# A change to a kernel

A Trainium2 kernel in raw Bass. Each change is traced through the code before it is run; then its result is given, and at the end why.

## The inputs

From the reference program:

~~~python
D_MODEL = 1024
BATCH = 1
SEQ = 2048
DEPTH = 2
DEC_BATCH = 8
DEC_SEQ = 1
PAST_LEN = 2048
PAGE_SIZE = 128
D_MIX = D_MODEL
A_HEADS = 8
A_KV_HEADS = 2
A_HEAD_DIM = 64
A_GROUP = A_HEADS // A_KV_HEADS
A_WIDTH = A_HEADS * A_HEAD_DIM
KV_WIDTH = A_KV_HEADS * A_HEAD_DIM
WINDOW = 128
BLOCK = 128
ROPE_THETA = 10000.0
B_WIDTH = D_MIX // 4
B_HEAD_DIM = 64
B_HEADS = B_WIDTH // B_HEAD_DIM
DECAY_LORA = 32
AAA_LORA = 32
B_SHIFT = 3 * B_WIDTH + DECAY_LORA + AAA_LORA
LNX_EPS = 1e-5 * 8 ** 2
C_WIDTH = D_MIX - A_WIDTH - B_WIDTH
C_BLOCKS = 4
C_BLOCK_DIM = C_WIDTH // C_BLOCKS
CONV_W = 4
LRU_C = 8.0
EPS = 1e-6
IN_SIZES = (A_WIDTH, KV_WIDTH, KV_WIDTH, A_WIDTH, B_SHIFT, B_WIDTH, C_WIDTH, C_WIDTH)
P_IN = sum(IN_SIZES)
IN_OFFSETS = tuple(int(o) for o in np.cumsum(IN_SIZES)[:-1])
B_OFFSETS = (B_WIDTH, 2 * B_WIDTH, 3 * B_WIDTH, 3 * B_WIDTH + DECAY_LORA)
kernel_name = "hymba_swa_rwkv7_rglru_step"
~~~

The reference program's inputs, by name, type and shape:

~~~text
x_prompt: float32 [1, 2048, 1024]
x_sample: float32 [8, 1, 1024]
c_prompt: float32 [1, 1024]
c_sample: float32 [8, 1024]
cache_swa_k: float32 [2, 8, 128, 2, 64]
cache_swa_v: float32 [2, 8, 128, 2, 64]
state_rwkv_shift: float32 [2, 8, 832]
state_rwkv_wkv: float32 [2, 8, 4, 64, 64]
state_lru_conv: float32 [2, 8, 3, 256]
state_lru_h: float32 [2, 8, 256]
norm_pre: float32 [2, 1024]
norm_post: float32 [2, 1024]
w_mod: float32 [2, 1024, 3072]
b_mod: float32 [2, 3072]
w_in: float32 [2, 1024, 2880]
w_out: float32 [2, 1024, 1024]
attn_sinks: float32 [2, 8]
rwkv_mu: float32 [2, 832]
rwkv_w0: float32 [2, 256]
rwkv_w_up: float32 [2, 32, 256]
rwkv_a0: float32 [2, 256]
rwkv_a_up: float32 [2, 32, 256]
rwkv_k_k: float32 [2, 256]
rwkv_k_a: float32 [2, 256]
rwkv_r_k: float32 [2, 4, 64]
rwkv_lnx_w: float32 [2, 256]
rwkv_lnx_b: float32 [2, 256]
lru_conv_w: float32 [2, 4, 256]
lru_conv_b: float32 [2, 256]
lru_gate_a_w: float32 [2, 4, 64, 64]
lru_gate_a_b: float32 [2, 256]
lru_gate_x_w: float32 [2, 4, 64, 64]
lru_gate_x_b: float32 [2, 256]
lru_lambda: float32 [2, 256]
~~~

## The kernel

This version passes the check below. Parts that the changes do not touch are left out, as marked.

~~~python
from contextlib import ExitStack
import numpy as np
import concourse.bass as bass
from concourse import mybir
ALU = mybir.AluOpType
ACT = mybir.ActivationFunctionType
F32 = mybir.dt.float32
BF16 = mybir.dt.bfloat16
AX_X = mybir.AxisListType.X
P = 128
D = 1024
KC = D // P
SEQ = 2048
NT = SEQ // P
DEPTH = 2
B = 8
HD = 64
HALF = HD // 2
HEADS = 8
KV = 2
CH = 64
NCH = P // CH
PAIRS = 2
U = PAIRS * NCH
LORA = 32
SHIFT = 832
PAST = 2048
SCALE = HD ** -0.5
EPS = 1e-6
LNX_EPS = 64e-5
LRU_C = 8.0
DECAY = float(np.exp(-0.5))
NEG = -1e30
PIN = 2880
C_R, C_K, C_V, C_WA, C_KA, C_Q, C_XC, C_VA, C_GB, C_GC, C_GA = (
    0, 256, 512, 768, 832, 960, 1472, 1728, 1856, 2112, 2368)
PRM = {}
# ... lines 38 to 41 left out
NPRM = sum(n for _, n in PRM.values())
CST = {}
for _name, _n in (("ident", 128), ("ones", 128), ("mst", 128), ("ms", 128), ("mit", 128), ("reset", 256)):
    CST[_name] = (sum(n for _, n in CST.values()), _n)
NCST = sum(n for _, n in CST.values())
DCST = {}
for _name, _n in (("perm", 128), ("stack", 64), ("rowb", 8), ("cos", 1), ("sin", 1)):
    DCST[_name] = (sum(n for _, n in DCST.values()), _n)
NDCST = sum(n for _, n in DCST.values())
def DONE(n):
    return n + 2
def BEFORE(n):
    return n + 1
def STEP(n, k, per):
    return n * per + (per + k)
class Link:
    def __init__(self, eng, sem, per):
        self.eng, self.sem, self.per, self.k, self.base = eng, sem, per, 0, 0
    def start(self, n):
        self.k, self.base = 0, n * self.per
    def __call__(self, ins):
        self.k += 1
        ins.then_inc(self.sem, 1)
        self.eng.wait_ge(self.sem, self.base + self.k)
    def end(self):
        assert self.k == self.per, (self.sem, self.k, self.per)
def over(ap, axis, count):
    v = ap.unsqueeze(axis)
    shape = list(v.shape)
    shape[axis] = count
    return v.to_broadcast(shape)
TILE_SEMS = """x_squared rms_root xn_ready xT_lo xT_hi hT_lo hT_hi
# ... lines 74 to 76 left out
 xv_mm xv_out xcT_mm xcb_ready conv_ready lru_mm gates_ready lru_exps lru_t lru_root h_ready yC_ready
 gbc_mm gbc_out gbcT_mm gates_T ga_mm ga_out
 rope_ready qT_mm kT_mm qT_ready kT_ready qbd
 s0_mm s1_mm neg0 neg1 es0 es1 exp0 exp1 pT0_mm pT1_mm pT0_act pT0_dve pT1_act pT1_dve pv_mm yA_tm yAT_mm yA_ready window_moved
 u_out y_mm y_sq y_root yn_ready ynT_mm yB_ready ytm_ready
 s_mm o0_mm o1_mm o_squared o_root o_ready""".split()
TILE_STEPS = {"inv_mm": 5, "inv_act": 5, "inv_dve": 4, "q_mm5": 5, "q_dve": 4, "rh_ready": 2, "rh_mm": 2, "u_mm": 2,
              "u_act": 2, "s_ready": 2}
ACT_SEMS = """rms_root hT_lo x_squared rk_out vwk_out pB_ready q_out xv_out tw_ready sgw_ready a_ready xcb_ready kknorm
 exps_ready gbc_out inv_act bt_out gates_T gates_ready lru_exps qT_ready kT_ready lru_root ga_out es0 es1 exp0 exp1
 u_act pT0_act pT1_act y_sq y_root yA_ready o_squared o_root""".split()
PE_SEMS = [k for k in TILE_SEMS + list(TILE_STEPS) if k.endswith("_mm") or k in ("xT_lo", "xT_hi", "q_mm5")]
DVE_SEMS = [k for k in TILE_SEMS + list(TILE_STEPS) if k not in PE_SEMS and k not in ACT_SEMS]
PE_STEPS = """ssq_mm proj_mm perm_mm lora_mm kk_mm lru_mm bonus_mm sa_mm vb_mm sr_mm s_mm mean_mm var_mm pt_mm pv_mm o_mm
 ossq_mm""".split()
ACT_STEPS = """root silu tw sig w kknorm gates lru_exps lru_root exp yroot oroot""".split()
DVE_STEPS = """sq ms h proj xs u kksq bonus_in skk vdiag bonus qrows s_new sr y neg ysq lru_t var pd h_new pt ys osq oms""".split()
SAMPLE_SEMS = ("pe", "act", "dve", "x_s", "in_small", "kv_in", "stored")
def AT(step, l):
    steps = next(x for x in (PE_STEPS, ACT_STEPS, DVE_STEPS) if step in x)
    return l * len(steps) + steps.index(step) + 1
DCHUNKS = [(128 * j, 128) for j in range(6)] + [(C_WA, 64), (C_KA, 128)] + [(C_Q + 128 * j, 128) for j in range(4)] + \
    [(C_XC, 128), (C_XC + 128, 128), (C_VA, 128), (C_GB, 128), (C_GB + 128, 128), (C_GC, 128), (C_GC + 128, 128)] + \
    [(C_GA + 128 * j, 128) for j in range(4)]
DGROUPS = ((C_R, 512, (0, 1, 2, 3)), (C_V, 448, (4, 5, 6, 7)), (C_Q, 512, (8, 9, 10, 11)), (C_XC, 384, (12, 13, 14)),
           (C_GB, 512, (15, 16, 17, 18)), (C_GA, 512, (19, 20, 21, 22)))
MODG = 3 * D // 512
ROWS = MODG + len(DGROUPS) + 2
DVE_X = 5
DVE_T, DVE_L, DVE_D, YVAR, OVAR = 38, 13, 49, 29, 36
def program(nc, d):
    with ExitStack() as ctx:
        def sb(name, shape, dt=F32):
            return ctx.enter_context(nc.sbuf_tensor(name, shape, dt))
        def sem(name):
            return ctx.enter_context(nc.semaphore(name))
# ... lines 113 to 138 left out
        RA = sb("RA", [P, 2048])
        RB = sb("RB", [P, 1024])
        small = sb("small", [P, 64])
        tw = sb("tw", [2 * LORA, P])
        W1 = sb("W1", [P, 4, 256])
# ... lines 144 to 150 left out
        G = sb("G", [P, 3, 512])
        Q = sb("Q", [P, U, CH])
        RH = sb("RH", [P, PAIRS, HD])
        Ub = sb("Ub", [P, PAIRS, HD])
        S = sb("S", [P, 2, PAIRS, HD])
# ... lines 156 to 159 left out
        xsT = sb("xsT", [P, KC, B])
        sgw, cum, cx, Em = (W1[:, k, :] for k in range(4))
        Ex = cx
        Nbd = W1[:, 0:2, :].rearrange("p a (b c) -> p (a b) c", c=P)
        NTbd = W1[:, 2:4, :].rearrange("p a (b c) -> p (a b) c", c=P)
        Qbd = NTbd
        av, kkv, kmod, tmp = (W2[:, k, :] for k in range(4))
        btk = W2[:, 0:2, :].rearrange("p a (b c) -> p (a b) c", c=P)
        ktk = W2[:, 2:4, :].rearrange("p a (b c) -> p (a b) c", c=P)
        ytm = W2[:, 0, :].rearrange("p (u v) -> p u v", v=HD)
        qT = stA[:, :].rearrange("p (c t) -> p c t", c=4)
        G2T, G3T, G4T = (G[:, k, :].rearrange("p (u c) -> p u c", c=P) for k in range(3))
        xr = G[:, 0:2, :].rearrange("p a b -> p (a b)")
# ... lines 173 to 177 left out
        PT = RB[:, :].rearrange("p (f s q) -> p f s q", f=2, q=P)
        rot = RB[:, 0:640]
        s = {k: sem("s_" + k) for k in TILE_SEMS + list(TILE_STEPS)}
        smp = {k: sem("d_" + k) for k in SAMPLE_SEMS}
        L = {k: sem("l_" + k) for k in (
            "const", "prm", "win", "wout", "wmod0", "wmod1", "wmod2", "mod_mm", "modT_mm", "row_mm", "row_out", "silu_c", "mod_out", "gpc", "gp_mm",
            "gp_out", "sp1", "sp2", "sp3", "cleared", "cast", "state", "x_in", "rope_in", "xr_in", "y_out",
            "dve_t", "dve_x", "act_t", "dve_l", "act_l", "zeros", "layer_end", "dve_d")}
        at = [0]
        def view(n, *shape):
            v = RA[:, at[0]:at[0] + n]
            at[0] += n
            if len(shape) == 2:
                v = v.rearrange("p (a b) -> p a b", b=shape[1])
            elif len(shape) == 3:
                v = v.rearrange("p (a b c) -> p a b c", b=shape[1], c=shape[2])
            return v
# ... lines 195 to 221 left out
        def dcon(name):
            o, n = DCST[name]
            return dcst[:, o:o + n]
        wmod = [v.rearrange("p (k c) -> p k c", c=P) for v in (RA[:, 0:1024], RA[:, 1024:2048], RB[:, :])]
        wmod_in = [L["wmod0"], L["wmod1"], L["wmod2"]]
        def par(name, rows=P):
            o, n = PRM[name]
            return prm[0:rows, o:o + n]
        def con(name):
            o, n = CST[name]
            return cst[:, o:o + n]
# ... lines 233 to 235 left out
        PS = {k: ctx.enter_context(nc.psum_tensor(k, [P, 512], F32))
              for k in ("G0", "G1", "M0", "M1", "M2", "M3", "M4", "M5")}
        G0, G1, M0, M1, M2, M3, M4, M5 = PS["G0"], PS["G1"], PS["M0"], PS["M1"], PS["M2"], PS["M3"], PS["M4"], PS["M5"]
# ... lines 239 to 241 left out
            sp.sem_inc(L["y_out"], 16)
            sp.sem_inc(L["state"], 16)
# ... lines 244 to 250 left out
                def rows(x, i):
                    return x[bass.ds(i * P, P), :]
                def load(i, n):
                    sp.dma_start(xa[:, :], rows(src, i)).then_inc(L["x_in"], 16)
                    sp.wait_ge(s["rope_ready"], BEFORE(n))
                    sp.dma_start(rope[:, :], d["rope"][i]).then_inc(L["rope_in"], 16)
                def residual_and_store(i, n):
                    sp.wait_ge(s["y_mm"], DONE(n))
                    sp.dma_start(xr, rows(src, i)).then_inc(L["xr_in"], 16)
                    sp.wait_ge(s["o_ready"], DONE(n))
                    sp.dma_start(rows(dst, i), ob).then_inc(L["y_out"], 16)
# ... lines 262 to 305 left out
        def _(pe):
# ... lines 307 to 309 left out
            def T(out, in_, rows=P):
                return nc.tensor.transpose(out, in_, ident[0:rows, 0:rows])
            def fill(out, col, width, ks):
                for k in ks:
                    last = mm(out[:, 0:width], hT[:, k, :], Win[:, k, col:col + width], start=k == 0, stop=k == KC - 1)
                return last
            with pe.Fori(0, DEPTH) as l:
                def to_channels(group, row, out, rows, chunks):
                    pe.wait_ge(L["row_out"], l * ROWS + (row + 1))
                    for start, width, column in chunks:
                        last = mm(out[0:width, column:column + rows], rowbuf[group % 2][0:rows, start:start + width],
                                  ident[0:rows, 0:rows], start=True, stop=True)
                    return last
                def mod_channels(g):
                    return to_channels(g, g, M0, 1 + B, [(P * j, P, 9 * (4 * g + j)) for j in range(4)])
# ... lines 325 to 344 left out
                def x_lo(m):
                    pe.wait_ge(s["xn_ready"], DONE(m))
                    pe.wait_ge(s["gbc_out"], BEFORE(m))
                    for k in range(4):
                        last = T(G0[:, P * k:P * k + P], xn[:, P * k:P * k + P])
                    last.then_inc(s["xT_lo"], 1)
                def x_hi(m):
                    pe.wait_ge(s["pT0_act"], BEFORE(m))
                    for k in range(4, 8):
                        last = T(M3[:, P * (k - 4):P * (k - 4) + P], xn[:, P * k:P * k + P])
                    last.then_inc(s["xT_hi"], 1)
                def fill_rk(m):
                    pe.wait_ge(s["hT_lo"], DONE(m))
                    pe.wait_ge(s["hT_hi"], DONE(m))
                    fill(G0, C_R, 512, range(KC)).then_inc(s["rk_mm"], 1)
                def fill_vwk(m):
                    pe.wait_ge(s["yA_tm"], BEFORE(m))
                    fill(G1, C_V, 448, range(KC)).then_inc(s["vwk_mm"], 1)
                def channels_rk(m):
                    pe.wait_ge(s["rk_out"], DONE(m))
                    pe.wait_ge(s["ytm_ready"], BEFORE(m))
                    for k in range(4):
                        last = T(M2[:, P * k:P * k + P], stA[:, P * k:P * k + P])
                    last.then_inc(s["rkT_mm"], 1)
                def channels_vw(m):
                    pe.wait_ge(s["vwk_out"], DONE(m))
                    pe.wait_ge(s["yB_ready"], BEFORE(m))
                    T(M3[:, 0:P], stB[:, 0:P])
                    T(M3[:, P:2 * P], stB[:, P:2 * P])
                    T(M3[0:64, 2 * P:3 * P], stB[:, 256:320]).then_inc(s["vwT_mm"], 1)
                def tile(n, ahead):
                    pe.wait_ge(s["xs_ready"], DONE(n))
                    pe.wait_ge(s["pT1_dve"], BEFORE(n))
                    T(M1[:, 0:P], xs[:, 4, :])
                    T(M1[:, P:2 * P], xs[:, 5, :]).then_inc(s["vbT_mm"], 1)
                    pe.wait_ge(s["tw_ready"], DONE(n))
                    pe.wait_ge(s["pT1_act"], BEFORE(n))
# ... lines 382 to 385 left out
                    pe.wait_ge(s["pB_ready"], DONE(n))
                    mm(M2[:, 0:256], ones, tmp, start=True, stop=True).then_inc(s["kksum_mm"], 1)
                    fill(G0, C_Q, 512, range(KC)).then_inc(s["q_mm"], 1)
                    fill(G1, C_XC, 384, range(KC)).then_inc(s["xv_mm"], 1)
                    pe.wait_ge(s["q_out"], DONE(n))
                    fill(G0, C_GB, 512, range(KC)).then_inc(s["gbc_mm"], 1)
                    pe.wait_ge(s["xv_out"], DONE(n))
                    pe.wait_ge(s["o_ready"], BEFORE(n))
# ... lines 394 to 396 left out
                    pe.wait_ge(s["kknorm"], DONE(n))
                    mm(M2[:, 256:512], ones, bonv[:, :], start=True, stop=True).then_inc(s["bonus_mm"], 1)
                    pe.wait_ge(s["bd_ready"], DONE(n))
                    pe.wait_ge(s["a_ready"], DONE(n))
                    pe.wait_ge(s["vst_ready"], DONE(n))
                    pe.wait_ge(s["s_ready"], STEP(n, 0, 2))
                    def gram(out, a, b):
                        for u in range(U):
                            last = mm(out[:, P * u:P * u + P], a[:, u, :], b[:, u, :], start=True, stop=True)
                        return last
                    gram(M0, bti, kap).then_inc(s["g1T_mm"], 1)
                    gram(M1, kap, bti).then_inc(s["g1_mm"], 1)
                    gram(M3, kti, kap).then_inc(s["g2T_mm"], 1)
                    pe.wait_ge(s["xcb_ready"], DONE(n))
                    gram(M4, bti, rti).then_inc(s["g3T_mm"], 1)
                    gram(M5, kti, rti).then_inc(s["g4T_mm"], 1)
                    pe.wait_ge(s["ntn_ready"], DONE(n))
                    def squares(level):
                        for u in range(U):
                            last = mm(M0[:, P * u:P * u + P], NTbd[:, u, :], Nbd[:, u, :], start=True, stop=True)
                        if level < 5:
                            for u in range(U):
                                last = mm(M1[:, P * u:P * u + P], Nbd[:, u, :], NTbd[:, u, :], start=True, stop=True)
                        last.then_inc(s["inv_mm"], 1)
                    def multiply(level):
                        pe.wait_ge(s["inv_act"], STEP(n, level, 5))
                        if level > 1:
                            pe.wait_ge(s["q_dve"], STEP(n, level - 1, 4))
                        for u in range(U):
                            last = mm(M2[:, CH * u:CH * u + CH], Nbd[:, u, :], Q[:, u, :], start=True, stop=True)
                        last.then_inc(s["q_mm5"], 1)
                    squares(1)
                    pe.wait_ge(s["g_ready"], DONE(n))
                    for u in range(U):
                        T(M3[:, P * u:P * u + P], bti[:, u, :])
                    for u in range(U):
                        last = T(M4[:, P * u:P * u + P], kti[:, u, :])
                    last.then_inc(s["btT_mm"], 1)
                    fill(G1, C_GA, 512, range(0, 2))
                    pe.wait_ge(s["bonus_out"], DONE(n))
                    multiply(1)
                    pe.wait_ge(s["inv_dve"], STEP(n, 1, 4))
                    squares(2)
                    pe.wait_ge(s["conv_ready"], DONE(n))
                    pe.wait_ge(s["bt_out"], DONE(n))
                    for k in range(4):
                        last = mm(M3[:, P * k:P * k + P], gatew[:, k, :], lu[:, k % 2, :], start=True, stop=True)
                    last.then_inc(s["lru_mm"], 1)
                    pe.wait_ge(s["gbc_out"], DONE(n))
                    for k in range(4):
                        last = T(M4[:, P * k:P * k + P], stA[:, P * k:P * k + P])
                    last.then_inc(s["gbcT_mm"], 1)
                    fill(G1, C_GA, 512, range(2, 4))
                    multiply(2)
                    pe.wait_ge(s["inv_dve"], STEP(n, 2, 4))
                    squares(3)
                    fill(G1, C_GA, 512, range(4, 6))
                    pe.wait_ge(s["rope_ready"], DONE(n))
                    pe.wait_ge(s["gates_ready"], DONE(n))
                    for k in range(4):
                        last = T(M3[:, P * k:P * k + P], qk[:, P * k:P * k + P])
                    last.then_inc(s["qT_mm"], 1)
                    pe.wait_ge(s["gates_T"], DONE(n))
                    T(M4[:, 0:P], qk[:, 512:640]).then_inc(s["kT_mm"], 1)
                    multiply(3)
                    pe.wait_ge(s["inv_dve"], STEP(n, 3, 4))
                    squares(4)
                    fill(G1, C_GA, 512, range(6, 8)).then_inc(s["ga_mm"], 1)
                    def scores(j, ma, mb):
                        for g, m in ((0, ma), (1, mb)):
                            mm(m[:, :].rearrange("p (c k) -> p c k", c=2), identb[:, :], over(mk[:, :], 1, 2),
                               start=True, stop=False, skip_group_check=True)
                            for c in range(2):
                                last = mm(m[:, 256 * c:256 * c + 256], qT[HD * g:HD * g + HD, 2 * j + c, :],
                                          kT[HD * g:HD * g + HD, :], start=False, stop=True, skip_group_check=True)
                        return last
                    multiply(4)
                    pe.wait_ge(s["inv_dve"], STEP(n, 4, 4))
                    squares(5)
                    pe.wait_ge(s["qT_ready"], DONE(n))
                    pe.wait_ge(s["kT_ready"], DONE(n))
                    scores(0, M3, M4).then_inc(s["s0_mm"], 1)
                    multiply(5)
                    def probs(j, ma, mb):
                        for f, m in ((0, ma), (1, mb)):
                            for k in range(4):
                                last = T(m[:, P * k:P * k + P], Pm[:, j, k, P * f:P * f + P])
                        return last
                    def values(j):
                        for k in range(4):
                            g = k % 2
                            for f in range(2):
                                last = mm(G1[:, HD * (4 * j + k):HD * (4 * j + k) + HD], PT[:, f, k, :],
                                          Vt[:, f, HD * g:HD * g + HD], start=f == 0, stop=f == 1)
                        return last
                    def right_side(m):
                        prev = S[:, m % 2]
                        for p in range(PAIRS):
                            u = NCH * p + m
                            mm(M5[:, HD * p:HD * p + HD], kap[:, u, :], prev[:, p, :], start=True, stop=False)
                            last = mm(M5[:, HD * p:HD * p + HD], G2T[:, u, :], Vst[:, u, :], start=False, stop=True)
                        last.then_inc(s["rh_mm"], 1)
                    def solve(m):
                        pe.wait_ge(s["rh_ready"], STEP(n, m + 1, 2))
                        for p in range(PAIRS):
                            u = NCH * p + m
                            last = mm(M5[:, P + HD * p:P + HD * p + HD], Qbd[:, u, :], RH[:, p, :], start=True, stop=True)
                        last.then_inc(s["u_mm"], 1)
                    def next_state(m):
                        prev = S[:, m % 2]
                        pe.wait_ge(s["u_act"], STEP(n, m + 1, 2))
                        for p in range(PAIRS):
                            u = NCH * p + m
                            o = M5[:, 256 + HD * p:256 + HD * p + HD]
                            mm(o, ident, prev[:, p, :], start=True, stop=False)
                            mm(o, btk[:, u, :], Ub[:, p, :], start=False, stop=False)
                            last = mm(o, ktk[:, u, :], Vst[:, u, :], start=False, stop=True)
                        return last
                    def outputs(m):
                        prev = S[:, m % 2]
                        for p in range(PAIRS):
                            u = NCH * p + m
                            o = M2[:, HD * u:HD * u + HD]
                            mm(o, rti[:, u, :], prev[:, p, :], start=True, stop=False)
                            mm(o, G3T[:, u, :], Ub[:, p, :], start=False, stop=False)
                            last = mm(o, G4T[:, u, :], Vst[:, u, :], start=False, stop=True)
                        return last
                    pe.wait_ge(L["zeros"], l + 1)
                    right_side(0)
                    scores(1, M0, M1).then_inc(s["s1_mm"], 1)
                    pe.wait_ge(s["qbd"], DONE(n))
                    solve(0)
# ... lines 529 to 532 left out
                    if ahead:
                        x_lo(n + 1)
                    pe.wait_ge(s["s_ready"], STEP(n, 1, 2))
                    right_side(1)
                    pe.wait_ge(s["pT0_act"], DONE(n))
# ... lines 538 to 567 left out
                    def project(h, o):
                        for k in range(KC):
                            last = mm(o[:, :], yT[:, k, :], Wout[:, k, 512 * h:512 * h + 512], start=k == 0,
                                      stop=k == KC - 1)
                        return last
# ... lines 573 to 594 left out
                def proj_channels(g):
                    first, _, chunks = DGROUPS[g]
                    return to_channels(g, MODG + g, M1, B, [(DCHUNKS[j][0] - first, DCHUNKS[j][1], B * j) for j in chunks])
# ... lines 598 to 664 left out
        def _(act):
            for name in ACT_SEMS:
                act.sem_inc(s[name], TILE_STEPS.get(name, 1))
            A = nc.scalar.activation
# ... lines 669 to 674 left out
            with act.Fori(0, DEPTH) as l:
# ... lines 676 to 694 left out
                def x_square(m):
                    act.wait_ge(L["x_in"], (m + 1) * 16)
                    act.wait_ge(s["rope_ready"], BEFORE(m))
                    A(RB[:, :], xa[:, :], ACT.Square, accum_out=small[:, 0:1]).then_inc(s["x_squared"], 1)
                def x_root(m):
                    act.wait_ge(L["dve_x"], m * DVE_X + 1)
                    A(small[:, 2:3], small[:, 1:2], ACT.Sqrt).then_inc(s["rms_root"], 1)
                def h_lo(m):
                    act.wait_ge(s["xT_lo"], DONE(m))
                    for k in range(4):
                        last = A(hT[:, k, :], G0[:, P * k:P * k + P], ACT.Identity, bias=mod[:, k, 0:1],
                                 scale=gs[:, k, 0:1])
                    last.then_inc(s["hT_lo"], 1)
                def copy_rk(m):
                    act.wait_ge(s["rk_mm"], DONE(m))
                    act.wait_ge(s["yAT_mm"], BEFORE(m))
                    A(stA[:, :], G0[:, :], ACT.Copy).then_inc(s["rk_out"], 1)
                def copy_vwk(m):
                    act.wait_ge(s["vwk_mm"], DONE(m))
                    act.wait_ge(s["yA_tm"], BEFORE(m))
                    A(stB[:, 0:320], G1[:, 0:320], ACT.Copy)
                    A(qk[:, 512:640], G1[:, 320:448], ACT.Copy).then_inc(s["vwk_out"], 1)
                def channels_rk(m):
                    act.wait_ge(s["rkT_mm"], DONE(m))
                    act.wait_ge(s["carried"], BEFORE(m))
                    A(pB[:, 0:4, 1:P + 1], M2[:, :].rearrange("p (c t) -> p c t", c=4), ACT.Copy)
                def channels_vw(m):
                    act.wait_ge(s["vwT_mm"], DONE(m))
                    A(pB[:, 4:6, 1:P + 1], M3[:, 0:256].rearrange("p (c t) -> p c t", c=2), ACT.Copy)
                    A(pB[0:64, 6, 1:P + 1], M3[0:64, 256:384], ACT.Copy).then_inc(s["pB_ready"], 1)
                def low_rank(m):
                    act.wait_ge(s["xs_ready"], DONE(m))
                    A(tw[0:32, :], xs[0:32, 6, :], ACT.Tanh)
                    A(tw[32:64, :], xs[32:64, 6, :], ACT.Copy).then_inc(s["tw_ready"], 1)
                def tile(n, ahead):
                    act.wait_ge(s["lora_mm"], DONE(n))
# ... lines 731 to 738 left out
                    act.wait_ge(s["kksum_mm"], DONE(n))
                    A(kkv, M2[:, 0:256], ACT.Sqrt).then_inc(s["kknorm"], 1)
                    act.wait_ge(s["cum_ready"], DONE(n))
                    A(Em, cum, ACT.Exp, scale=DECAY)
                    A(Ep[:, :], cum, ACT.Exp, scale=-DECAY)
                    A(Ex, cx, ACT.Exp, scale=-DECAY).then_inc(s["exps_ready"], 1)
                    act.wait_ge(s["q_mm"], DONE(n))
                    A(qk[:, 0:512], G0[:, :], ACT.Copy).then_inc(s["q_out"], 1)
                    act.wait_ge(s["xv_mm"], DONE(n))
                    act.wait_ge(s["window_moved"], BEFORE(n))
                    A(stA[:, 0:256], G1[:, 0:256], ACT.Copy)
                    A(Vt[:, 1, :], G1[:, 256:384], ACT.Copy).then_inc(s["xv_out"], 1)
                    act.wait_ge(s["xcT_mm"], DONE(n))
                    act.wait_ge(s["conv_ready"], BEFORE(n))
                    A(xcb[:, :, 3:P + 3], M4[:, 0:256].rearrange("p (c t) -> p c t", c=2), ACT.Copy)\
                        .then_inc(s["xcb_ready"], 1)
                    act.wait_ge(s["gbc_mm"], DONE(n))
                    A(stA[:, :], G0[:, :], ACT.Silu).then_inc(s["gbc_out"], 1)
                    def power(level):
                        act.wait_ge(s["inv_mm"], STEP(n, level, 5))
                        if level > 1:
                            act.wait_ge(s["q_mm5"], STEP(n, level - 1, 5))
                        A(Nbd, M0[:, :].rearrange("p (u c) -> p u c", c=P), ACT.Copy).then_inc(s["inv_act"], 1)
                    power(1)
                    act.wait_ge(s["btT_mm"], DONE(n))
                    A(btk, M3[:, :].rearrange("p (u c) -> p u c", c=P), ACT.Copy)
                    A(ktk, M4[:, :].rearrange("p (u c) -> p u c", c=P), ACT.Copy).then_inc(s["bt_out"], 1)
                    power(2)
                    act.wait_ge(s["gbcT_mm"], DONE(n))
                    act.wait_ge(s["o1_mm"], BEFORE(n))
                    A(yT[:, 4:8, :], M4[:, :].rearrange("p (c t) -> p c t", c=4), ACT.Copy).then_inc(s["gates_T"], 1)
                    act.wait_ge(s["lru_mm"], DONE(n))
                    for c in range(2):
# ... lines 772 to 774 left out
                    act.wait_ge(s["gates_ready"], DONE(n))
                    act.wait_ge(L["y_out"], n * 16 + 16)
                    power(3)
                    for c in range(2):
# ... lines 779 to 784 left out
                    act.wait_ge(s["qT_mm"], DONE(n))
                    A(qT[:, :, :], M3[:, :].rearrange("p (c t) -> p c t", c=4), ACT.Copy).then_inc(s["qT_ready"], 1)
                    act.wait_ge(s["kT_mm"], DONE(n))
                    A(kT[:, P:2 * P], M4[:, 0:P], ACT.Copy).then_inc(s["kT_ready"], 1)
                    power(4)
                    if ahead:
# ... lines 791 to 798 left out
                    def exps(j, ma, mb, neg, es, done):
                        act.wait_ge(neg, DONE(n))
                        if j == 0:
                            act.wait_ge(s["yC_ready"], DONE(n))
                        A(small[:, 40 + 4 * j:44 + 4 * j], small[:, 32 + 4 * j:36 + 4 * j], ACT.Exp).then_inc(es, 1)
                        for k in range(4):
                            m = mb if k % 2 else ma
                            last = A(Pm[:, j, k, :], m[:, 256 * (k // 2):256 * (k // 2) + 256], ACT.Exp,
                                     bias=small[:, 16 + 4 * j + k:17 + 4 * j + k], scale=SCALE,
                                     accum_out=small[:, 24 + 4 * j + k:25 + 4 * j + k])
                        last.then_inc(done, 1)
                    exps(0, M3, M4, s["neg0"], s["es0"], s["exp0"])
                    act.wait_ge(s["u_mm"], STEP(n, 1, 2))
                    A(Ub[:, :, :], M5[:, P:2 * P].rearrange("p (a b) -> p a b", a=2), ACT.Copy).then_inc(s["u_act"], 1)
                    act.wait_ge(s["pT0_mm"], DONE(n))
                    A(PT[:, 0, :, :], M3[:, :].rearrange("p (k q) -> p k q", k=4), ACT.Copy).then_inc(s["pT0_act"], 1)
                    exps(1, M0, M1, s["neg1"], s["es1"], s["exp1"])
                    if ahead:
                        h_lo(n + 1)
                    act.wait_ge(s["u_mm"], STEP(n, 2, 2))
                    A(Ub[:, :, :], M5[:, P:2 * P].rearrange("p (a b) -> p a b", a=2), ACT.Copy).then_inc(s["u_act"], 1)
                    act.wait_ge(s["pT1_mm"], DONE(n))
                    A(PT[:, 0, :, :], M0[:, :].rearrange("p (k q) -> p k q", k=4), ACT.Copy).then_inc(s["pT1_act"], 1)
                    act.wait_ge(s["ytm_ready"], DONE(n))
                    A(Q[:, :, :], ytm[:, :, :], ACT.Square).then_inc(s["y_sq"], 1)
# ... lines 824 to 882 left out
        def _(dve):
# ... lines 884 to 899 left out
            with dve.Fori(0, DEPTH) as l:
# ... lines 901 to 943 left out
                def x_mean(m):
                    front.start(m)
                    dve.wait_ge(s["x_squared"], DONE(m))
                    front(ts(small[:, 1:2], small[:, 0:1], 1.0 / D, EPS, ALU.mult, ALU.add))
                def x_norm(m):
                    dve.wait_ge(s["rms_root"], DONE(m))
                    front(rcp(small[:, 7:8], small[:, 2:3]))
                    ts(xn, xa[:, :], small[:, 7:8], None, ALU.mult).then_inc(s["xn_ready"], 1)
                def h_hi(m):
                    dve.wait_ge(s["xT_hi"], DONE(m))
                    for k in range(4, 8):
                        last = ts(hT[:, k, :], M3[:, P * (k - 4):P * (k - 4) + P], gs[:, k, 0:1], mod[:, k, 0:1],
                                  ALU.mult, ALU.add)
                    last.then_inc(s["hT_hi"], 1)
# ... lines 958 to 960 left out
                def token_shift(m):
# ... lines 962 to 968 left out
                    dve.wait_ge(s["xs_ready"], DONE(m))
                    cp(pB[:, :, 0:1], pB[:, :, P:P + 1]).then_inc(s["carried"], 1)
                    dve.wait_ge(s["y_mm"], BEFORE(m))
                    front(tt(kkr.rearrange("p (c t) -> p c t", c=2), xs[:, 2:4, :], over(par("kk"), 2, P), ALU.mult))
                    tt(tmp, kkr, kkr, ALU.mult).then_inc(s["sq_ready"], 1)
                    front.end()
                def tile(n, ahead):
# ... lines 976 to 1008 left out
                    dve.wait_ge(s["vwk_out"], DONE(n))
                    dve.wait_ge(L["rope_in"], (n + 1) * 16)
                    q4 = qk[:, :].rearrange("p (h a f) -> p h a f", a=2, f=HALF)
                    r4 = rot.rearrange("p (h a f) -> p h a f", a=2, f=HALF)
# ... lines 1013 to 1021 left out
                    dve.wait_ge(s["g1_mm"], DONE(n))
                    stt(Nbd, u3(M1), -1.0, over(con("ms"), 1, U), ALU.mult, ALU.mult).then_inc(s["ntn_ready"], 1)
                    dve.wait_ge(s["ntn_ready"], DONE(n))
                    for h in range(2):
                        r = slice(HD * h, HD * h + HD)
                        last = tt(Q[r, :, :], NTbd[r, :, r], over(ident[r, r], 1, U), ALU.add)
                    link(last)
                    dve.wait_ge(s["o_ready"], BEFORE(n))
                    dve.wait_ge(s["g2T_mm"], DONE(n))
                    tt(G2T, u3(M3), over(con("mst"), 1, U), ALU.mult)
                    dve.wait_ge(s["g3T_mm"], DONE(n))
                    tt(G3T, u3(M4), over(con("mit"), 1, U), ALU.mult)
                    dve.wait_ge(s["g4T_mm"], DONE(n))
                    tt(G4T, u3(M5), over(con("mit"), 1, U), ALU.mult).then_inc(s["g_ready"], 1)
                    dve.wait_ge(s["bonus_mm"], DONE(n))
                    tt(bonv[:, :], M2[:, 256:512], xsv, ALU.mult).then_inc(s["bonus_out"], 1)
                    def power_T(level):
                        dve.wait_ge(s["inv_mm"], STEP(n, level, 5))
                        cp(NTbd, u3(M1)).then_inc(s["inv_dve"], 1)
                    def product(level):
                        dve.wait_ge(s["q_mm5"], STEP(n, level, 5))
                        tt(Q[:, :, :], Q[:, :, :], M2[:, 0:256].rearrange("p (u c) -> p u c", c=CH), ALU.add)\
                            .then_inc(s["q_dve"], 1)
                    power_T(1)
                    dve.wait_ge(s["xcb_ready"], DONE(n))
                    cw, cb = par("cw"), par("cb")
                    for c in range(2):
                        last = ts(lu[:, c, :], xcb[:, c, 0:P], cw[:, c:c + 1], cb[:, c:c + 1], ALU.mult, ALU.add)
                    link(last)
                    for t in range(1, 4):
# ... lines 1052 to 1054 left out
                        link(last)
                    cp(xcb[:, :, 0:3], xcb[:, :, P:P + 3]).then_inc(s["conv_ready"], 1)
                    product(1)
                    power_T(2)
# ... lines 1059 to 1061 left out
                    stt(lth, la2, 1.0, lth, ALU.add, ALU.mult).then_inc(s["lru_t"], 1)
                    product(3)
                    power_T(4)
                    product(4)
                    if ahead:
                        x_mean(n + 1)
                    dve.wait_ge(s["lru_root"], DONE(n))
                    ts(lth[:, :, 0:1], lth[:, :, 0:1], flag[:, 0:1], None, ALU.max)
                    link(tt(la2, lgi, lu, ALU.mult))
                    tt(la2, la2, lth, ALU.mult)
                    link(ms(flag[:, :], 0.0))
                    for c in range(2):
                        last = nc.vector.tensor_tensor_scan(lh[:, c, :], laa[:, c, :], la2[:, c, :], hcar[:, c:c + 1],
# ... lines 1075 to 1079 left out
                    def maxima(j, ma, mb, ready, neg):
                        dve.wait_ge(ready, DONE(n))
                        mx = small[:, 8 + 4 * j:12 + 4 * j].rearrange("p (c g) -> p c g", g=2)
                        for g, m in ((0, ma), (1, mb)):
                            last = red(mx[:, :, g], m[:, :].rearrange("p (c k) -> p c k", c=2), AX_X, ALU.max)
                        link(last)
                        m4, sk = small[:, 8 + 4 * j:12 + 4 * j], par("sink")[:, 4 * j:4 * j + 4]
                        link(stt(m4, m4, SCALE, sk, ALU.mult, ALU.max))
                        ts(small[:, 16 + 4 * j:20 + 4 * j], m4, -1.0, None, ALU.mult)
                        tt(small[:, 32 + 4 * j:36 + 4 * j], sk, m4, ALU.subtract).then_inc(neg, 1)
                    dve.wait_ge(s["inv_mm"], STEP(n, 5, 5))
                    link(ms(Qbd, 0.0))
                    maxima(0, M3, M4, s["s0_mm"], s["neg0"])
                    dve.wait_ge(s["q_mm5"], STEP(n, 5, 5))
                    for h in range(2):
                        r = slice(HD * h, HD * h + HD)
                        last = tt(Qbd[r, :, r], Q[r, :, :], M2[r, 0:256].rearrange("p (u c) -> p u c", c=CH), ALU.add)
                    last.then_inc(s["qbd"], 1)
                    def rhs(m):
                        dve.wait_ge(s["rh_mm"], STEP(n, m + 1, 2))
                        ts(RH[:, :, :], M5[:, 0:P].rearrange("p (a b) -> p a b", a=2), -1.0, None, ALU.mult)\
                            .then_inc(s["rh_ready"], 1)
                    def state(m, ready, value):
                        dve.wait_ge(ready, value)
                        pend = Ep[:, :].rearrange("p (a t) -> p a t", a=2)[:, :, CH * m + CH - 1:CH * m + CH]
                        tt(S[:, (m + 1) % 2, :, :], M5[:, 256:384].rearrange("p (a b) -> p a b", a=2),
                           pend.to_broadcast([P, 2, HD]), ALU.mult).then_inc(s["s_ready"], 1)
                    rhs(0)
                    maxima(1, M0, M1, s["s1_mm"], s["neg1"])
                    dve.wait_ge(s["pT0_mm"], DONE(n))
                    cp(PT[:, 1, :, :], M4[:, :].rearrange("p (k q) -> p k q", k=4)).then_inc(s["pT0_dve"], 1)
                    if ahead:
                        x_norm(n + 1)
                    state(0, s["s_mm"], DONE(n))
                    rhs(1)
                    dve.wait_ge(s["pT1_mm"], DONE(n))
                    cp(PT[:, 1, :, :], M1[:, :].rearrange("p (k q) -> p k q", k=4)).then_inc(s["pT1_dve"], 1)
                    if ahead:
                        h_hi(n + 1)
# ... lines 1119 to 1140 left out
                    cp(Vt[:, 0, :], Vt[:, 1, :])
                    cp(mk[:, 0:P], mkprev[:, 1, :]).then_inc(s["window_moved"], 1)
                    dve.wait_ge(s["ynT_mm"], DONE(n))
                    yb = Ep
# ... lines 1145 to 1175 left out
                def signal(ins, step):
                    ins.then_inc(smp["dve"], 1)
                    dve.wait_ge(smp["dve"], AT(step, l))
# ... lines 1179 to 1311 left out
def _lay_out(inp):
    f = np.float32
    g = {k: np.ascontiguousarray(np.asarray(v)) for k, v in inp.items()}
    def channels(x, n):
        return x.reshape(DEPTH, n, P).transpose(0, 2, 1)
    def heads(x, axis):
        sh = list(x.shape)
        x = x.reshape(sh[:axis] + [KV, 4, HD] + sh[axis + 1:])
        x = np.moveaxis(x, axis, axis + 1)
        return x.reshape(sh)
# ... lines 1322 to 1333 left out
    dsink = np.concatenate([np.tile(sinks, (1, B)), np.zeros((DEPTH, 64), f)], axis=1)[:, :, None]
# ... lines 1335 to 1364 left out
    reset = np.tile((np.arange(256) % CH != 0).astype(f), (P, 1))
# ... lines 1366 to 1379 left out
    a["dcst"] = np.concatenate([perm, np.tile(np.eye(HD, dtype=f), (2, 1)), rowb, cos[PAST, i % HALF][:, None],
                                (sin[PAST, i % HALF] * sign)[:, None]], axis=1)
    return {k: np.ascontiguousarray(v, dtype=f) for k, v in a.items()}
_OUTS = {
# ... lines 1384 to 1387 left out
def kernel(**inputs):
# ... lines 1389 to 1392 left out
    d = {k: nc.dram_tensor("in_" + k, v.shape, F32, kind="ExternalInput").ap() for k, v in arrays.items()}
    d.update({k: nc.dram_tensor("out_" + k, v, F32, kind="ExternalOutput").ap() for k, v in _OUTS.items()})
    d["x_mid"] = nc.dram_tensor("x_mid", (SEQ, D), F32, kind="Internal").ap()
# ... lines 1396 to 1416 left out
~~~

## The check

Each version is built for the chip and then run in the instruction-level simulator with its race detector on. The run must end, and the outputs must be finite and agree with the reference within bounds. A version can fail by a data race, a semaphore race, a deadlock, NaN or inf, wrong values, a read of memory that it has not written, or a refusal by the build. The simulator fills memory that was never written with NaN and refuses most reads of bytes that still belong to an earlier tile.

## Change 1, to the kernel above

~~~diff
--- before.py
+++ after.py
@@ -80,7 +80,7 @@
  s0_mm s1_mm neg0 neg1 es0 es1 exp0 exp1 pT0_mm pT1_mm pT0_act pT0_dve pT1_act pT1_dve pv_mm yA_tm yAT_mm yA_ready window_moved
  u_out y_mm y_sq y_root yn_ready ynT_mm yB_ready ytm_ready
  s_mm o0_mm o1_mm o_squared o_root o_ready""".split()
-TILE_STEPS = {"inv_mm": 5, "inv_act": 5, "inv_dve": 4, "q_mm5": 5, "q_dve": 4, "rh_ready": 2, "rh_mm": 2, "u_mm": 2,
+TILE_STEPS = {"inv_mm": 5, "inv_act": 5, "inv_dve": 5, "q_mm5": 5, "q_dve": 4, "rh_ready": 2, "rh_mm": 2, "u_mm": 2,
               "u_act": 2, "s_ready": 2}
 ACT_SEMS = """rms_root hT_lo x_squared rk_out vwk_out pB_ready q_out xv_out tw_ready sgw_ready a_ready xcb_ready kknorm
  exps_ready gbc_out inv_act bt_out gates_T gates_ready lru_exps qT_ready kT_ready lru_root ga_out es0 es1 exp0 exp1
@@ -103,7 +103,7 @@
 MODG = 3 * D // 512
 ROWS = MODG + len(DGROUPS) + 2
 DVE_X = 5
-DVE_T, DVE_L, DVE_D, YVAR, OVAR = 38, 13, 49, 29, 36
+DVE_T, DVE_L, DVE_D, YVAR, OVAR, QINIT = 38, 13, 49, 29, 36, 11
 def program(nc, d):
     with ExitStack() as ctx:
         def sb(name, shape, dt=F32):
@@ -163,6 +163,8 @@
         Nbd = W1[:, 0:2, :].rearrange("p a (b c) -> p (a b) c", c=P)
         NTbd = W1[:, 2:4, :].rearrange("p a (b c) -> p (a b) c", c=P)
         Qbd = NTbd
+        Nh = [W1[HD * h:HD * h + HD, :, :].rearrange("p a b -> p (a b)").rearrange("p (w u c) -> p w u c", w=2, c=P)
+              [:, :, :, HD * h:HD * h + HD] for h in range(2)]
         av, kkv, kmod, tmp = (W2[:, k, :] for k in range(4))
         btk = W2[:, 0:2, :].rearrange("p a (b c) -> p (a b) c", c=P)
         ktk = W2[:, 2:4, :].rearrange("p a (b c) -> p (a b) c", c=P)
@@ -181,7 +183,7 @@
         smp = {k: sem("d_" + k) for k in SAMPLE_SEMS}
         L = {k: sem("l_" + k) for k in (
             "const", "prm", "win", "wout", "wmod0", "wmod1", "wmod2", "mod_mm", "modT_mm", "row_mm", "row_out", "silu_c", "mod_out", "gpc", "gp_mm",
-            "gp_out", "sp1", "sp2", "sp3", "cleared", "cast", "state", "x_in", "rope_in", "xr_in", "y_out",
+            "gp_out", "sp1", "sp2", "sp3", "cleared", "settled", "cast", "state", "x_in", "rope_in", "xr_in", "y_out",
             "dve_t", "dve_x", "act_t", "dve_l", "act_l", "zeros", "layer_end", "dve_d")}
         at = [0]
         def view(n, *shape):
@@ -412,18 +414,23 @@
                     gram(M5, kti, rti).then_inc(s["g4T_mm"], 1)
                     pe.wait_ge(s["ntn_ready"], DONE(n))
                     def squares(level):
-                        for u in range(U):
-                            last = mm(M0[:, P * u:P * u + P], NTbd[:, u, :], Nbd[:, u, :], start=True, stop=True)
-                        if level < 5:
+                        pe.sem_inc(L["settled"], 1)
+                        for w in range(2 if level < 5 else 1):
                             for u in range(U):
-                                last = mm(M1[:, P * u:P * u + P], Nbd[:, u, :], NTbd[:, u, :], start=True, stop=True)
+                                for h, m in ((0, M0), (1, M1)):
+                                    last = mm(m[HD * h:HD * h + HD, 256 * w + CH * u:256 * w + CH * u + CH],
+                                              Nh[h][:, 1 - w, u, :], Nh[h][:, w, u, :], start=True, stop=True)
                         last.then_inc(s["inv_mm"], 1)
                     def multiply(level):
                         pe.wait_ge(s["inv_act"], STEP(n, level, 5))
+                        pe.wait_ge(s["inv_dve"], STEP(n, level, 5))
                         if level > 1:
                             pe.wait_ge(s["q_dve"], STEP(n, level - 1, 4))
+                        pe.sem_inc(L["settled"], 1)
                         for u in range(U):
-                            last = mm(M2[:, CH * u:CH * u + CH], Nbd[:, u, :], Q[:, u, :], start=True, stop=True)
+                            for h, m in ((0, M2), (1, G0)):
+                                r = slice(HD * h, HD * h + HD)
+                                last = mm(m[r, CH * u:CH * u + CH], Nh[h][:, 0, u, :], Q[r, u, :], start=True, stop=True)
                         last.then_inc(s["q_mm5"], 1)
                     squares(1)
                     pe.wait_ge(s["g_ready"], DONE(n))
@@ -435,7 +442,6 @@
                     fill(G1, C_GA, 512, range(0, 2))
                     pe.wait_ge(s["bonus_out"], DONE(n))
                     multiply(1)
-                    pe.wait_ge(s["inv_dve"], STEP(n, 1, 4))
                     squares(2)
                     pe.wait_ge(s["conv_ready"], DONE(n))
                     pe.wait_ge(s["bt_out"], DONE(n))
@@ -448,7 +454,6 @@
                     last.then_inc(s["gbcT_mm"], 1)
                     fill(G1, C_GA, 512, range(2, 4))
                     multiply(2)
-                    pe.wait_ge(s["inv_dve"], STEP(n, 2, 4))
                     squares(3)
                     fill(G1, C_GA, 512, range(4, 6))
                     pe.wait_ge(s["rope_ready"], DONE(n))
@@ -459,7 +464,6 @@
                     pe.wait_ge(s["gates_T"], DONE(n))
                     T(M4[:, 0:P], qk[:, 512:640]).then_inc(s["kT_mm"], 1)
                     multiply(3)
-                    pe.wait_ge(s["inv_dve"], STEP(n, 3, 4))
                     squares(4)
                     fill(G1, C_GA, 512, range(6, 8)).then_inc(s["ga_mm"], 1)
                     def scores(j, ma, mb):
@@ -471,7 +475,6 @@
                                           kT[HD * g:HD * g + HD, :], start=False, stop=True, skip_group_check=True)
                         return last
                     multiply(4)
-                    pe.wait_ge(s["inv_dve"], STEP(n, 4, 4))
                     squares(5)
                     pe.wait_ge(s["qT_ready"], DONE(n))
                     pe.wait_ge(s["kT_ready"], DONE(n))
@@ -756,9 +759,13 @@
                     A(stA[:, :], G0[:, :], ACT.Silu).then_inc(s["gbc_out"], 1)
                     def power(level):
                         act.wait_ge(s["inv_mm"], STEP(n, level, 5))
-                        if level > 1:
+                        if level == 1:
+                            act.wait_ge(L["dve_t"], n * DVE_T + QINIT)
+                        else:
                             act.wait_ge(s["q_mm5"], STEP(n, level - 1, 5))
-                        A(Nbd, M0[:, :].rearrange("p (u c) -> p u c", c=P), ACT.Copy).then_inc(s["inv_act"], 1)
+                        k = 2 if level < 5 else 1
+                        A(Nh[0][:, 0:k], M0[0:HD, 0:256 * k].rearrange("p (w u c) -> p w u c", w=k, c=CH), ACT.Copy)\
+                            .then_inc(s["inv_act"], 1)
                     power(1)
                     act.wait_ge(s["btT_mm"], DONE(n))
                     A(btk, M3[:, :].rearrange("p (u c) -> p u c", c=P), ACT.Copy)
@@ -1026,6 +1033,7 @@
                         r = slice(HD * h, HD * h + HD)
                         last = tt(Q[r, :, :], NTbd[r, :, r], over(ident[r, r], 1, U), ALU.add)
                     link(last)
+                    assert link.k == QINIT, link.k
                     dve.wait_ge(s["o_ready"], BEFORE(n))
                     dve.wait_ge(s["g2T_mm"], DONE(n))
                     tt(G2T, u3(M3), over(con("mst"), 1, U), ALU.mult)
@@ -1037,11 +1045,15 @@
                     tt(bonv[:, :], M2[:, 256:512], xsv, ALU.mult).then_inc(s["bonus_out"], 1)
                     def power_T(level):
                         dve.wait_ge(s["inv_mm"], STEP(n, level, 5))
-                        cp(NTbd, u3(M1)).then_inc(s["inv_dve"], 1)
+                        k = 2 if level < 5 else 1
+                        cp(Nh[1][:, 0:k], M1[HD:P, 0:256 * k].rearrange("p (w u c) -> p w u c", w=k, c=CH))\
+                            .then_inc(s["inv_dve"], 1)
                     def product(level):
                         dve.wait_ge(s["q_mm5"], STEP(n, level, 5))
-                        tt(Q[:, :, :], Q[:, :, :], M2[:, 0:256].rearrange("p (u c) -> p u c", c=CH), ALU.add)\
-                            .then_inc(s["q_dve"], 1)
+                        for h, m in ((0, M2), (1, G0)):
+                            r = slice(HD * h, HD * h + HD)
+                            last = tt(Q[r, :, :], Q[r, :, :], m[r, 0:256].rearrange("p (u c) -> p u c", c=CH), ALU.add)
+                        last.then_inc(s["q_dve"], 1)
                     power_T(1)
                     dve.wait_ge(s["xcb_ready"], DONE(n))
                     cw, cb = par("cw"), par("cb")
@@ -1065,6 +1077,7 @@
                     product(4)
                     if ahead:
                         x_mean(n + 1)
+                    power_T(5)
                     dve.wait_ge(s["lru_root"], DONE(n))
                     ts(lth[:, :, 0:1], lth[:, :, 0:1], flag[:, 0:1], None, ALU.max)
                     link(tt(la2, lgi, lu, ALU.mult))
@@ -1091,9 +1104,9 @@
                     link(ms(Qbd, 0.0))
                     maxima(0, M3, M4, s["s0_mm"], s["neg0"])
                     dve.wait_ge(s["q_mm5"], STEP(n, 5, 5))
-                    for h in range(2):
+                    for h, m in ((0, M2), (1, G0)):
                         r = slice(HD * h, HD * h + HD)
-                        last = tt(Qbd[r, :, r], Q[r, :, :], M2[r, 0:256].rearrange("p (u c) -> p u c", c=CH), ALU.add)
+                        last = tt(Qbd[r, :, r], Q[r, :, :], m[r, 0:256].rearrange("p (u c) -> p u c", c=CH), ALU.add)
                     last.then_inc(s["qbd"], 1)
                     def rhs(m):
                         dve.wait_ge(s["rh_mm"], STEP(n, m + 1, 2))
~~~

### Trace

1. Hunks in order.
- `TILE_STEPS["inv_dve"]` goes from 4 to 5.
- A constant `QINIT = 11` is added.
- `Nh[h]` is a new view of `W1`: partitions 64h to 64h+63, `w` choosing N (0) or NT (1), `u` 0..3, columns 64h to 64h+63 of each 128.
- A semaphore `settled` is added.
- `squares` writes `M0[0:64]` and `M1[64:128]` with K=64, M=64, N=64 matmuls.
- `multiply` writes `M2[0:64]` and `G0[64:128]` and waits for both `inv_act` and `inv_dve`. Four `inv_dve` waits before `squares` go.
- `power` (ACT) copies `M0[0:64]` into `Nh[0]`; level 1 waits on `dve_t`.
- `power_T` (DVE) copies `M1[64:128]` into `Nh[1]`; `power_T(5)` is new.
- `product` and the `Qbd` build read `M2` and `G0`.

2. View arithmetic. `W1` flattened is 1024 columns, so `w=2, c=128` gives `u=4`. `w=0` covers columns 0..511, which is `Nbd`; `w=1` covers 512..1023, which is `NTbd`. For `w=0` the product is lhsT=NT, rhs=N, hence N·N; for `w=1` lhsT=N, rhs=NT, hence NT·NT. These are the old orientations. Outputs land at 256w+64u; the largest end is 256+192+64=512, inside the 2 KiB bank. The copies read `0:256k` as (w,u,c) with c=64, which is the same order. At level 5 only `w=0` is written and k=1 reads 256 columns, so no stale column is read.

3. Are the dropped off-diagonal blocks needed? The Q initialisation takes only `NTbd[r, :, r]`, and `Qbd` is cleared by `ms(Qbd, 0.0)` before its diagonal is filled. The old `multiply` did contract over all 128 rows with a 64-wide Q, which is a per-head result only if N is block diagonal. The names `bd_ready` and `Nbd` and the per-head initialisation agree with that; the mask contents are in the omitted part of `_lay_out`. The unwritten off-diagonal blocks have no later reader in this inversion.

4. Operand legality. For h=1 the stationary and moving operands start at partition 64 and the output at partition 64, giving tile (64,64); for h=0, tile (0,0). The Trainium skill's PSUM page warns that two different row tiles must not write one bank at once. Here row tile 0 writes only `M0` or `M2`, and row tile 64 only `M1` or `G0`, so alternating h never shares a bank. Each small matmul is its own start/stop group, and nothing later accumulates on it. The copies have three free dimensions at most, and each `tt` has one PSUM input.

5. Semaphore counts. `STEP(n, k, 5)` for `inv_dve` is 5n+5+k. At n=0, levels 1..5 ask for 6..10; at n=1, 11..15; at n=31, 161..165. Each tile must increment five times: `power_T(1)`, `(2)`, `(4)`, `(5)` are printed, and level 3 lies in the lines left out before `product(3)`. The old count of 4 needed it too. The DVE initial increment is in omitted lines; ACT's uses `TILE_STEPS.get`, and the name belongs to `DVE_SEMS`. No stray old `STEP(n, level, 4)` for `inv_dve` remains in the printed code. `q_dve` stays 4: only the last of the two adds increments.

6. Does `power(1)` overwrite NT before Q is built? ACT now writes NT rows 0:64, which DVE's Q initialisation reads. ACT waits for `n * DVE_T + QINIT`, and `Link` uses base n*38 plus k. The assert after `link(last)` fixes k at 11 there. Part of the count lies in omitted lines, so the number itself is not countable here. With k=11 the ACT wait is met exactly when the initialisation finishes. `power_T(1)` follows on DVE after that link wait. Closed subject to the count.

7. WAR on N, h=1. `multiply(level-1)` now reads `Nh[1][:, 0]`, which `power_T(level)` overwrites while waiting only for `inv_mm`. For level 2, DVE runs `product(1)` first, which waits for `q_mm5` of level 1. The same holds for `product(3)` before `power_T(4)` and `product(4)` before `power_T(5)`. For level 3, `squares(3)` is issued after `multiply(2)`, and the TensorE page says matmuls complete in program order, so `inv_mm` covers it. ACT keeps its explicit `q_mm5` wait.

8. RAW and WAR for `squares` without its wait. `squares(2)` reads both halves and rewrites `M0` and `M1`. Just before it, `multiply(1)` waits for `inv_act` 5n+6 and `inv_dve` 5n+6, which cover both copies. The same pair precedes `squares(3)`, `(4)`, `(5)`. `scores(1, M0, M1)` comes after `multiply(5)`, whose `inv_dve` level 5 wait covers `power_T(5)` reading `M1`. The fifth copy is counted for this, and because `multiply(5)` reads it.

9. G0 is the new shared bank. Its earlier content is the `C_GB` fill, read by ACT's Silu. `multiply(1)` on PE comes before the explicit `gbc_out` wait. Can it overwrite G0 during Silu? It waits for `inv_act` level 1, incremented by `power(1)`, which is behind Silu on ACT. ACT is a strict FIFO, and the increment is attached to the later engine instruction, so Silu has finished. Next levels: `multiply(k)` waits for `q_dve` k-1, incremented after the h=1 add reads G0. Level 5 is read by the `Qbd` build, which increments `qbd`; PE waits `qbd` DONE(n) before `solve(0)`, and `x_lo(n + 1)` writes G0 only after that. `h_lo(n+1)` reads G0 behind `xT_lo`. No other printed G0 access falls in between.

10. M2 columns 256:512 hold the bonus until `bonus_out`, waited for before `multiply(1)`. Q read-after-write in `product(k)`: its `q_mm5` wait follows PE's `q_dve` k-1 wait, so the old adds are complete. The two adds touch disjoint partitions.

11. Deadlock. `power(1)` needs DVE link 11, reached before DVE's `o_ready` and g2T waits, so it needs nothing from `power(1)`. `multiply(1)` needs `power_T(1)`, which precedes DVE's `xcb_ready` wait. `power_T(5)` needs `squares(5)`, directly behind `multiply(4)`, which needs `inv_act` 4, `inv_dve` 4 and `q_dve` 3. ACT's `power(4)` needs `q_mm5` 3. None needs `lru_root` or anything behind `power_T(5)`. `x_mean(n+1)` already stood ahead of this point.

12. `ms(Qbd, 0.0)` comes after `inv_mm` level 5, so `squares(5)` has finished with NT; `multiply(5)` and `power(5)` use only N columns, disjoint from NT.

13. `settled` is incremented only by PE and no printed line waits on it, so no wait can be met wrongly. Ten increments per tile give 320 over 32 tiles. One more semaphore leaves the total, as far as printed, below the 256 on the core, of which some are reserved.

14. Weighing. No fault was found. The riskiest new access is the h=1 product in `G0` while Silu may still read it and `x_lo` will reuse it; the `inv_act` wait in `multiply` and the `qbd` wait before `solve(0)` close it. What remains is the uncounted `QINIT` and the omitted DVE lines. The forecast is a pass.

Verdict before the run: it passes the check (chance of passing: 84 in 100).

### Result

The version passed the check. It also gave the right result on a Trainium2 chip.

## Why change 1 passed

A near version failed with a data race:

~~~text
RaceCondition: Single-core race (core 0)
WRITE(W1) without proper synchronization with prior op READ(W1) which is DVE instruction #85, but this WRITE is only synchronized with DVE instructions through #84.
Prior Instruction I-2684 : DVE TensorTensor wait:S[s_ntn_ready]>=R[DVE_tmp_2605] out=[dt.float32@Q_set:[[256, 64], [1, 256]]] in=[dt.float32@W1_set+512:[[1024, 64], [128, 4], [1, 64]], dt.float32@cst_set:[[896, 64], [0, 4], [1, 64]]] op=AluOpType.add 
[cut]
~~~

From that version to this one:

~~~diff
--- before.py
+++ after.py
@@ -104,5 +104,5 @@
 ROWS = MODG + len(DGROUPS) + 2
 DVE_X = 5
-DVE_T, DVE_L, DVE_D, YVAR, OVAR = 38, 13, 49, 29, 36
+DVE_T, DVE_L, DVE_D, YVAR, OVAR, QINIT = 38, 13, 49, 29, 36, 11
 def program(nc, d):
     with ExitStack() as ctx:
@@ -184,5 +184,5 @@
         L = {k: sem("l_" + k) for k in (
             "const", "prm", "win", "wout", "wmod0", "wmod1", "wmod2", "mod_mm", "modT_mm", "row_mm", "row_out", "silu_c", "mod_out", "gpc", "gp_mm",
-            "gp_out", "sp1", "sp2", "sp3", "cleared", "cast", "state", "x_in", "rope_in", "xr_in", "y_out",
+            "gp_out", "sp1", "sp2", "sp3", "cleared", "settled", "cast", "state", "x_in", "rope_in", "xr_in", "y_out",
             "dve_t", "dve_x", "act_t", "dve_l", "act_l", "zeros", "layer_end", "dve_d")}
         at = [0]
@@ -415,4 +415,5 @@
                     pe.wait_ge(s["ntn_ready"], DONE(n))
                     def squares(level):
+                        pe.sem_inc(L["settled"], 1)
                         for w in range(2 if level < 5 else 1):
                             for u in range(U):
@@ -426,4 +427,5 @@
                         if level > 1:
                             pe.wait_ge(s["q_dve"], STEP(n, level - 1, 4))
+                        pe.sem_inc(L["settled"], 1)
                         for u in range(U):
                             for h, m in ((0, M2), (1, G0)):
@@ -758,5 +760,7 @@
                     def power(level):
                         act.wait_ge(s["inv_mm"], STEP(n, level, 5))
-                        if level > 1:
+                        if level == 1:
+                            act.wait_ge(L["dve_t"], n * DVE_T + QINIT)
+                        else:
                             act.wait_ge(s["q_mm5"], STEP(n, level - 1, 5))
                         k = 2 if level < 5 else 1
@@ -1030,4 +1034,5 @@
                         last = tt(Q[r, :, :], NTbd[r, :, r], over(ident[r, r], 1, U), ALU.add)
                     link(last)
+                    assert link.k == QINIT, link.k
                     dve.wait_ge(s["o_ready"], BEFORE(n))
                     dve.wait_ge(s["g2T_mm"], DONE(n))
~~~

The weakest place is the first inversion level. Before the change ACT wrote only `Nbd`, and `NTbd` was rewritten by DVE's own `power_T(1)`, behind `link(last)`. Now ACT's `power(1)` writes `Nh[0][:, 0:k]` with k=2: rows 0 to 63 of both N and NT. DVE's Q initialisation reads `NTbd[r, :, r]` in those rows, and `inv_mm` does not cover it. `squares(1)` starts from `ntn_ready`, incremented one DVE instruction earlier.

`act.wait_ge(L["dve_t"], n * DVE_T + QINIT)` closes this: `link(last)` makes the read's completion the eleventh `dve_t` step, and `assert link.k == QINIT, link.k` pins that count at build.

The near version has neither line. Its message names the read, I-2684: `W1_set+512`, 64 partitions, four runs of 64, output `Q_set`. That is the h=0 initialisation. The write is synchronised with DVE only through #84, likely the `stt` that raises `ntn_ready`, while the read is #85. The writer is cut off; it is likely ACT's `power(1)`, since `Nh[1]` covers rows 64 up and DVE writes it behind the link.

The rule comes from the message and the code: a semaphore raised before a read does not order a later write on another engine after that read. No printed line waits on `settled`; what it serves is not shown.

The trace in hindsight. Step 6 decided it: it names the read of NT rows 0:64, the ACT write and the `dve_t` wait that orders them, which is the pair that the near version's race points to. Steps 7 to 9 close the other risks with printed waits and with engine order (program order of matmuls in step 7, ACT's FIFO in step 9), and recounting gives the same values: 161 to 165 for `inv_dve` at n=31, ten `settled` increments per tile. Step 3 rested on masks left out, step 5 on the unprinted level 3 copy and DVE's initial increment, step 6 on the unprinted part of the link count, and step 13 on a semaphore total that cannot be formed. The pass settles these for this build. The trace ranked `G0` as riskiest; the near version shows that the level 1 write to `W1` races without its wait, and shows nothing about `G0`.

To carry over. When a change regroups a buffer's copies so that another engine writes part of it, list every earlier reader of the newly covered bytes and check that the new writer's wait counts an increment made after that read, not one made just before it.
